# A change to a kernel

A Trainium2 kernel in Tile for eight cores. Each change is traced through the code before it is run; then its result is given, and at the end why.

## The inputs

From the reference program:

~~~python
D_MODEL = 1024
BATCH = 1
SEQ = 256
DEPTH = 2
DEC_BATCH = 1
DEC_SEQ = 256
PAST_LEN = 128
HA = 8
D_NOPE = 64
D_ROPE = 32
D_V = 64
D_CQ = 384
D_C = 256
ROPE_BASE = 10000.0
QB = 128
MLA_SCALE = (D_NOPE + D_ROPE) ** -0.5
HB = 8
KVB = 2
GQ = HB // KVB
HD = 64
WINDOW = 128
WB = 128
WIN_SCALE = HD ** -0.5
NUM_BUCKETS = 32
MAX_DIST = 128
N_GROUPS = 4
EPG = 8
N_EXPERTS = N_GROUPS * EPG
TOP_K = 2
D_EXPERT = 256
MOE_BLK = 256
SPLITS = [D_CQ, D_CQ + D_C, D_CQ + D_C + D_ROPE,
          D_CQ + D_C + D_ROPE + HB * HD,
          D_CQ + D_C + D_ROPE + HB * HD + KVB * HD,
          D_CQ + D_C + D_ROPE + HB * HD + 2 * KVB * HD,
          D_CQ + D_C + D_ROPE + HB * HD + 2 * KVB * HD + D_MODEL]
N_IN = SPLITS[-1] + D_MODEL
EPS = 1e-6
NEG = -1e30
kernel_name = 'hybrid_mla_wingqa_hiermoe_encoder'
_drawn_inputs = setup_float32
def setup_float32(seed: int = 0) -> dict:
    key = jax.random.key(0)
    ks = jax.random.split(key, 24)
    L, D, F, E = DEPTH, D_MODEL, D_EXPERT, N_EXPERTS
    def nrm(k, shape, scale):
        return jax.random.normal(k, shape, jnp.float32) * scale
    return {
        'x_prompt': nrm(ks[0], (BATCH, SEQ, D), 1.0),
        'x_sample': nrm(ks[1], (DEC_BATCH, DEC_SEQ, D), 1.0),
        'rel_bias': nrm(ks[2], (NUM_BUCKETS, HB), 0.5),
        'ln_mix': 1.0 + nrm(ks[3], (L, D), 0.02),
        'w_in': nrm(ks[4], (L, D, N_IN), D ** -0.5),
        'ln_cq': 1.0 + nrm(ks[5], (L, D_CQ), 0.02),
        'ln_ckv': 1.0 + nrm(ks[6], (L, D_C), 0.02),
        'w_uq': nrm(ks[7], (L, D_CQ, HA * (D_NOPE + D_ROPE)), D_CQ ** -0.5),
        'w_ukv': nrm(ks[8], (L, D_C, HA * (D_NOPE + D_V)), D_C ** -0.5),
        'w_oa': nrm(ks[9], (L, HA * D_V, D), (HA * D_V) ** -0.5),
        'sink': nrm(ks[10], (L, HB), 0.5),
        'w_ob': nrm(ks[11], (L, HB * HD, D), (HB * HD) ** -0.5),
        'w_out': nrm(ks[12], (L, D, D), D ** -0.5),
        'ln_ffn': 1.0 + nrm(ks[13], (L, D), 0.02),
        'w_gr': nrm(ks[14], (L, D, N_GROUPS), D ** -0.5),
        'b_gr': nrm(ks[15], (L, N_GROUPS), 0.01),
        'w_er': nrm(ks[16], (L, D, E), D ** -0.5),
        'b_er': nrm(ks[17], (L, E), 0.01),
        'w_gate': nrm(ks[18], (L, E, D, F), D ** -0.5),
        'w_up': nrm(ks[19], (L, E, D, F), D ** -0.5),
        'w_down': nrm(ks[20], (L, E, F, D), F ** -0.5),
        'ln_final': 1.0 + nrm(ks[21], (D,), 0.02),
    }
def setup_float32(seed=0):
    import zlib
    import numpy as np
    out = dict(_drawn_inputs(seed))
    spreads = {}
    factors = {'ln_mix': 3.139,
     'ln_cq': 4.628,
     'sink': 41.064,
     'b_gr': 11.657,
     'ln_final': 20.648,
     'b_er': 3.184}
    for name, (base, spread) in spreads.items():
        noise = np.random.default_rng([zlib.crc32(name.encode()), seed]).standard_normal(out[name].shape)
        drawn = base * np.exp(spread * noise) if base else spread * noise
        out[name] = __import__('jax').numpy.asarray(drawn.astype(out[name].dtype))
    for name, factor in factors.items():
        out[name] = (out[name] * factor).astype(out[name].dtype)
    return out
def setup_inputs():
    return {k: jnp.asarray(v).astype(jnp.bfloat16) for k, v in setup_float32(0).items()}
~~~

## The kernel

This version passes the check below. Parts that the changes do not touch are left out, as marked.

~~~python
import math
import numpy as np
import ml_dtypes
import concourse.bass as bass
import concourse.tile as tile
from concourse import mybir
from concourse.kernels.custom_comms.mesh import tile_mesh_allgather_device, tile_mesh_alltoall_device
BF = mybir.dt.bfloat16
HF = mybir.dt.float16
F32 = mybir.dt.float32
I32 = mybir.dt.int32
ALU = mybir.AluOpType
ACTF = mybir.ActivationFunctionType
AX = mybir.AxisListType
CORES = [list(range(8))]
ALLAX = ("core_a", "core_b", "hbm")
L = 2
EPS = 1e-6
MLA_SCALE = 96 ** -0.5
SLOT = 64
WIN = 4
BIG = 1024.0
NEG = -1e30
C_CQ, C_CKV, C_KR, C_QB, C_KB, C_VB, C_GA, C_GB = 0, 384, 640, 672, 1184, 1312, 1440, 2464
def input_shard_spec():
    return {
        "x_prompt": (None, ("core_b", "hbm"), None),
        "x_sample": (None, ("core_b", "hbm"), None),
        "w_gate": (None, ALLAX, None, None),
        "w_up": (None, ALLAX, None, None),
        "w_down": (None, ALLAX, None, None),
    }
def bc(ap, axis, n):
    shp = list(ap.shape)
    shp[axis] = n
    return ap.broadcast_to(shp)
def _bucket(rel):
    n = np.abs(rel)
    nf = np.maximum(n, 1).astype(np.float32)
    v = np.log(nf / np.float32(8)) / np.float32(math.log(16.0)) * np.float32(8)
    large = np.minimum(8 + v.astype(np.int32), 15)
    return np.where(rel > 0, 16, 0) + np.where(n < 8, n, large)
def _tables():
# ... lines 44 to 51 left out
    cs = np.zeros((4, 32, 2, 64), np.float32)
# ... lines 53 to 69 left out
    cst[:, 384:448] = np.arange(64)[None] - BIG
    return oh, cs.reshape(128, 128), sel.reshape(128, 128), cst
def kernel(tc, ins, outs):
    nc = tc.nc
    PE, V, S, G, SY = nc.tensor, nc.vector, nc.scalar, nc.gpsimd, nc.sync
    oh_np, cs_np, sel_np, cst_np = _tables()
    bf = ml_dtypes.bfloat16
    oh_d = nc.inline_tensor(oh_np.astype(bf), name="c_oh")
    cs_d = nc.inline_tensor(cs_np, name="c_cs")
    sel_d = nc.inline_tensor(sel_np.astype(bf), name="c_sel")
    cst_d = nc.inline_tensor(np.ascontiguousarray(cst_np[:, :384]).astype(np.float16), name="c_cst")
    iota_d = nc.inline_tensor(np.ascontiguousarray(cst_np[:, 384:448]).astype(np.float16), name="c_iota")
    bias_d = nc.dram_tensor("bias_scratch", [8, 320], BF)
    pid = nc.partition_id()
    pb = pid % 4
    ps4 = pid // 4
    from contextlib import ExitStack
    with ExitStack() as es:
# ... lines 88 to 92 left out
        fp_pool = es.enter_context(tc.psum_pool(name="psf", bufs=1))
        es.enter_context(tc.manual_schedule(engines={mybir.EngineType.PE, mybir.EngineType.Activation, mybir.EngineType.DVE}))
        inflight = []
        win_now = [WIN]
        SYNC = mybir.DependencyInfo(mybir.DependencyClass.Sync, mybir.DependencyReason.DATA)
        holds = {}
        def wload(out, in_, hold=None):
            d = SY.dma_start(out=out, in_=in_)
            if hold in holds:
                tc.add_manual_dep(d.ins, holds.pop(hold).name, SYNC, reason="exchange first")
            w = win_now[0]
            if len(inflight) >= w:
                tc.add_manual_dep(d.ins, inflight[-w].name, SYNC, reason="load window")
            inflight.append(d.ins)
        def bank(shape, dt=F32, name="bank"):
            return pp.tile(shape, dt, name=name, tag="bank")
        xa = ap.tile([64, 2, 1024], BF, name="xa", tag="t4", bufs=5)
        SY.dma_start(out=xa[:, 0, :], in_=ins["x_prompt"][0])
        SY.dma_start(out=xa[:, 1, :], in_=ins["x_sample"][0])
        rb = cpool.tile([33, 8], BF, name="rb")
        V.memset(rb[32:33, :], 1.0)
        oht = cpool.tile([33, 320], BF, name="oht")
        cst = cpool.tile([128, 384], HF, name="cst")
        S.dma_start(out=cst[:], in_=cst_d[:, :])
        sel = cpool.tile([64, 2, 64], BF, name="sel")
        S.dma_start(out=sel[:], in_=sel_d[bass.ds(ps4 * 64, 64), :].rearrange("p (a b) -> p a b", a=2))
        gv = cpool.tile([64, 128], BF, name="gv")
        V.memset(gv[:], 0.0)
        S.dma_start(out=gv[0:16, :], in_=ins["ln_mix"].rearrange("l (k p) -> (l k) p", p=128))
        G.dma_start(out=gv[16:22, :], in_=ins["ln_cq"].rearrange("l (k p) -> (l k) p", p=128))
        G.dma_start(out=gv[22:26, :], in_=ins["ln_ckv"].rearrange("l (k p) -> (l k) p", p=128))
        gv2 = cpool.tile([64, 128], BF, name="gv2")
        V.memset(gv2[:], 0.0)
        ones = cpool.tile([128, 128], BF, name="ones")
        V.memset(ones[:], 1.0)
        one32 = cpool.tile([128, 128], F32, name="one32")
        V.memset(one32[:], 1.0)
        mhalf = cpool.tile([128, 1], F32, name="mhalf")
        V.memset(mhalf[:], -0.5)
        warm = cpool.tile([128, 512], BF, name="warm")
        V.memset(warm[:], 0.0)
        wps = fp_pool.tile([128, 512], F32, name="wps")
        def fill(n):
            for _ in range(n):
                PE.matmul(wps[:], lhsT=warm[:, 0:128], rhs=warm[:], start=True, stop=True)
        cstb = cpool.tile([128, 128], BF, name="cstb")
        V.tensor_copy(cstb[:], cst[:, 0:128])
        identb = cstb[:]
        id32 = cpool.tile([128, 128], F32, name="id32")
        V.tensor_copy(id32[:], cst[:, 0:128])
        flipb = cpool.tile([128, 128], BF, name="flipb")
# ... lines 144 to 146 left out
        gain = cpool.tile([128, 2, 64], F32, name="gain")
        bias = cpool.tile([128, 4, 256], BF, name="bias")
        sink8 = cpool.tile([128, 2, 4], F32, name="sink8")
        browb = cpool.tile([128, 2, 36], F32, name="browb")
        fill(12)
        x = ap.tile([128, 8, 64], F32, name="x", tag="x", bufs=2)
        xps = bank([128, 8, 64])
        for k in range(8):
            for m in range(2):
                PE.matmul(xps[:, k, :], lhsT=xa[:, m, k * 128:(k + 1) * 128], rhs=sel[:, m, :], start=(m == 0), stop=(m == 1))
        gps = bank([128, 64], BF)
        PE.transpose(gps[:], gv[:], identb[0:64, 0:64])
        V.tensor_copy(gain[:, 0, :], gps[:])
        bsb = cpool.tile([8, 320], BF, name="bsb")
        def gained(src, K, g0, g1=0):
            xg = ap.tile([128, K, 64], F32, name="xg", tag="t2", bufs=3)
            V.tensor_tensor(xg[:], src, bc(gain[:, g1, g0:g0 + K].rearrange("p (k o) -> p k o", o=1), 2, 64), ALU.mult)
            return xg
        def mean_sq(terms, nfeat, M=64):
            ss = bank([M, 1])
            for i in range(M // 64):
                mmsum(ss[64 * i:64 * i + 64, :], [(t, one32[:, 0:1]) for t in terms])
            nt = ap.tile([M, 4], F32, name="nt", tag="nt", bufs=4)
            return ss, nt
        def diag(y, y2=None):
            dg = ap.tile([64, 64], F32, name="dg", tag="dg", bufs=2)
            if y2 is None:
                V.tensor_scalar(dg[:], id32[0:64, 0:64], y, None, ALU.mult)
            else:
                V.tensor_scalar(dg[:], id32[0:64, 0:64], y, y2, ALU.mult, ALU.mult)
            return dg
        def spread(dg):
            rs_ = bank([128, 1, 64])
            PE.matmul(rs_[:, 0, :], lhsT=one32[0:64, :], rhs=dg[:], start=True, stop=True)
            return rs_
        def mmsum(out, terms, first=True, last=True):
            for n, (a, b) in enumerate(terms):
                PE.matmul(out, lhsT=a, rhs=b, start=(first and n == 0), stop=(last and n == len(terms) - 1))
        keep = {}
        def load_mixer(l):
            win_now[0] = 4 if l == 0 else 3
            win = ins["w_in"][l].rearrange("(k p) n -> p k n", p=128)
            wz = wpool.tile([128, 8, 1440], BF, name="wz")
            for a, b, n in ((C_CKV, C_QB, 2), (C_KB, C_GA, 2), (0, C_CKV, 2), (C_QB, C_KB, 4)):
                for i in range(n):
                    c = slice(8 // n * i, 8 // n * (i + 1))
                    wload(out=wz[:, c, a:b], in_=win[:, c, a:b])
                if l == 0 and a == C_KB:
                    cs = keep["cs"] = cpool.tile([128, 2, 64], F32, name="cs")
                    SY.dma_start(out=cs[96:128], in_=cs_d[bass.ds(pb * 32, 32), :].rearrange("p (a b) -> p a b", a=2))
                    SY.dma_start(out=cs[64:96], in_=cs_d[bass.ds(pb * 32, 32), :].rearrange("p (a b) -> p a b", a=2))
                    SY.dma_start(out=oht[:], in_=oh_d[:, bass.ds(192 - pb * 64, 320)])
                    SY.dma_start(out=rb[0:32, :], in_=ins["rel_bias"][:, :])
            wuq = wpool.tile([128, 3, 8, 128], BF, name="wuq")
            for i in range(3):
                wload(out=wuq[:, i, :, 0:96], in_=ins["w_uq"][l][128 * i:128 * i + 128, :].rearrange("p (h c) -> p h c", c=96), hold="rows")
            wukv = wpool.tile([128, 2, 1024], BF, name="wukv")
            for i in range(2):
                wload(out=wukv[:, i], in_=ins["w_ukv"][l][128 * i:128 * i + 128, :])
            if l == 0:
                sink = keep["sink"] = cpool.tile([128, 2, 4], BF, name="sink")
                for i in range(2):
                    SY.dma_start(
                        out=sink[64 * i:64 * i + 64],
                        in_=bc(ins["sink"][:, 4 * i:4 * i + 4].rearrange("(o l) h -> o l h", o=1), 0, 64),
                    )
            woa = wpool.tile([128, 4, 1024], BF, name="woa")
            wob = wpool.tile([128, 4, 1024], BF, name="wob")
            wout = wpool.tile([128, 8, 1024], BF, name="wout")
            wkr = wpool.tile([128, 8, 64], BF, name="wkr")
            wukT = wpool.tile([64, 2, 8, 128], BF, name="wukT")
            wgs = [mpool.tile([128, 6144], BF, name="wm") for _ in range(3)]
            wgv = [w[:].rearrange("p (k n) -> p k n", n=2048) for w in wgs]
            def load_gate(m):
                for k in range(8):
                    wload(out=wgv[k // 3][:, k % 3, 1024 * m:1024 * m + 1024], in_=win[:, k, C_GA + 1024 * m:C_GA + 1024 * m + 1024], hold="gate")
            def load_ob():
                for i in range(2):
                    wobv = ins["w_ob"][l][256 * i:256 * i + 256, :].rearrange("(j p) n -> p j n", p=64)
                    for j in range(2):
                        wload(out=wob[64 * i:64 * i + 64, 2 * j:2 * j + 2], in_=wobv[:, 2 * j:2 * j + 2])
            def load_oa():
                for i in range(4):
                    wload(out=woa[:, i], in_=ins["w_oa"][l][128 * i:128 * i + 128, :])
                for i in range(8):
                    wload(out=wout[:, i], in_=ins["w_out"][l][128 * i:128 * i + 128, :])
            if l == 0:
                load_gate(0)
                load_ob()
                load_gate(1)
                load_oa()
            else:
                load_ob()
                load_oa()
# ... lines 241 to 243 left out
            if l == 0:
                SY.dma_start(out=gv2[0:16, :], in_=ins["ln_ffn"].rearrange("l (k p) -> (l k) p", p=128))
                SY.dma_start(out=gv2[16:24, :], in_=ins["ln_final"].rearrange("(k p) -> k p", p=128))
                iota = keep["iota"] = cpool.tile([128, 64], HF, name="iota")
                SY.dma_start(out=iota[:], in_=iota_d[:, :])
                brow = keep["brow"] = cpool.tile([1, 2, 36], BF, name="brow")
                wr = keep["wr"] = cpool.tile([128, 2, 8, 36], BF, name="wr")
                for lz in range(L):
                    SY.dma_start(out=brow[:, lz, 0:4], in_=ins["b_gr"][lz:lz + 1, :])
                    SY.dma_start(out=brow[:, lz, 4:36], in_=ins["b_er"][lz:lz + 1, :])
                    SY.dma_start(out=wr[:, lz, :, 0:4], in_=ins["w_gr"][lz].rearrange("(k p) e -> p k e", p=128))
                    SY.dma_start(out=wr[:, lz, :, 4:36], in_=ins["w_er"][lz].rearrange("(k p) e -> p k e", p=128))
            return wz, wkr, wuq, wukv, wukT, woa, wob, wout, wgv
        def load_experts(l):
            ew = []
            for e in range(4):
                wme = mpool.tile([128, 6144], BF, name="wm")
                wgu = wme[:, 0:4096].rearrange("p (k n) -> p k n", k=8)
                wdn = wme[:, 4096:6144].rearrange("p (k n) -> p k n", k=2)
                for i in range(2):
                    c = slice(4 * i, 4 * i + 4)
                    wload(out=wgu[:, c, 0:256], in_=ins["w_gate"][l, e].rearrange("(k p) n -> p k n", p=128)[:, c])
                    wload(out=wgu[:, c, 256:512], in_=ins["w_up"][l, e].rearrange("(k p) n -> p k n", p=128)[:, c])
                for i in range(2):
                    wload(out=wdn[:, i], in_=ins["w_down"][l, e][128 * i:128 * i + 128, :])
                ew.append((wgu, wdn))
            return ew
        def prepare(l):
            wz, wkr, wuq, wukv, wukT = wts[:5]
            V.tensor_copy(wkr[:, :, 0:32], wz[:, :, C_KR:C_KR + 32])
            V.tensor_copy(wkr[:, :, 32:48], wz[:, :, C_KR + 16:C_KR + 32])
            V.tensor_copy(wkr[:, :, 48:64], wz[:, :, C_KR:C_KR + 16])
        def prepare_heads(l):
            wz, wkr, wuq, wukv, wukT = wts[:5]
            for kt in range(3):
                V.tensor_copy(wuq[:, kt, :, 96:112], wuq[:, kt, :, 80:96])
                V.tensor_copy(wuq[:, kt, :, 112:128], wuq[:, kt, :, 64:80])
            for kt in range(2):
                tp = bank([64, 8, 128], BF)
                for hh in range(8):
                    PE.transpose(tp[:, hh, :], wukv[:, kt, 128 * hh:128 * hh + 64], identb)
                S.copy(wukT[:, kt], tp[:])
        wts = load_mixer(0)
        cs, sink, iota, brow, wr = (keep[n] for n in ("cs", "sink", "iota", "brow", "wr"))
        ew = load_experts(0)
        xs = xps
        for l in range(L):
            wz, wkr, wuq, wukv, wukT, woa, wob, wout, wgv = wts
            full = l == 0
            parts = range(2 if full else 1)
            KB, VB, CK, KR = (0, 1, 4, 8) if full else (0, 1, 2, 4)
            NS = 9 if full else 5
            AD = F32 if full else HF
            hg = ap.tile([128, 8, 64], F32, name="xg", tag="t2", bufs=3)
            sq = ap.tile([128, 8, 64], F32, name="sq", tag="t2", bufs=3)
            sr = ap.tile([128, 2, 64], F32, name="sr", tag="sr")
            h = ap.tile([128, 8, 64], HF, name="h", tag="h", bufs=1)
            halves = (slice(0, 4), slice(4, 8))
            for n, c in enumerate(halves):
                S.activation(sq[:, c], xs[:, c], ACTF.Square)
                V.tensor_tensor(hg[:, c], xs[:, c], bc(gain[:, 0, 8 * l + c.start:8 * l + c.stop].rearrange("p (k o) -> p k o", o=1), 2, 64), ALU.mult)
                S.copy(h[:, c], hg[:, c])
            for n, c in enumerate(halves):
                V.tensor_reduce(sr[:, n, :], sq[:, c].rearrange("p k t -> p t k"), AX.X, ALU.add)
            hs = [h]
            if full:
                hl = ap.tile([128, 8, 64], HF, name="hl", tag="hl")
                for c in halves:
                    V.tensor_tensor(hl[:, c], hg[:, c], h[:, c], ALU.subtract)
                hs.append(hl)
            if l == 0:
                S.copy(x[:], xs[:])
                prepare(0)
            def split(dst, src, p=slice(0, 128)):
                if full:
                    S.copy(dst[0], src)
                    V.tensor_tensor(dst[1], src, dst[0], ALU.subtract)
                else:
                    S.copy(dst[0], src)
            def zmm(out, w):
                mmsum(out, [(w(k), hx[:, k, :]) for hx in hs for k in range(8)])
            kvs = ap.tile([128, NS, 64], HF, name="kvs", tag="kvs")
            V.memset(kvs[:, KR, :], 0.0)
            ckv = bank([128, 2, 64])
            for hx in hs:
                for c in halves:
                    for j in range(2):
                        for k in range(c.start, c.stop):
                            PE.matmul(ckv[:, j, :], lhsT=wz[:, k, C_CKV + 128 * j:C_CKV + 128 * j + 128], rhs=hx[:, k, :], start=(hx is h and j == 0 and k == 0), stop=(hx is hs[-1] and j == 1 and k == 7))
            ss, nt0 = mean_sq([sr[:, 0, :], sr[:, 1, :]], 1024)
            V.tensor_scalar(nt0[:, 0:1], ss[:], 1.0 / 1024, EPS, ALU.mult, ALU.add)
            r0 = nt0[:, 1:2]
            G.tensor_tensor(r0, nt0[:, 0:1], mhalf[0:64, :], ALU.pow)
            sqk = ap.tile([128, 2, 64], F32, name="sqk", tag="sqk")
            S.activation(sqk[:], ckv[:], ACTF.Square)
            ckg = ap.tile([128, 2, 64], F32, name="ckg", tag="ckg")
# ... lines 340 to 348 left out
            rbc = ap.tile([128, 1, 64], F32, name="rbc", tag="rbc")
            V.tensor_copy(rbc[:], rp[:])
            csr = ap.tile([128, 2, 64], F32, name="csr", tag="csr")
            V.tensor_tensor(csr[64:128], cs[64:128], bc(rbc[64:128], 1, 2), ALU.mult)
            krt = ap.tile([96, 2, 64], F32, name="krt", tag="krt")
            V.tensor_tensor(krt[64:96, 0, :], kr[64:96], csr[64:96, 0, :], ALU.mult)
            V.tensor_tensor(krt[64:96, 1, :], kr[96:128], csr[96:128, 1, :], ALU.mult)
            if full:
                V.tensor_tensor(krt[64:96, 0, :], krt[64:96, 0, :], krt[64:96, 1, :], ALU.add)
                V.tensor_copy(kvs[64:96, KR, :], krt[64:96, 0, :])
                V.tensor_tensor(kvs[96:128, KR, :], krt[64:96, 0, :], kvs[64:96, KR, :], ALU.subtract)
            else:
                V.tensor_tensor(kvs[64:96, KR, :], krt[64:96, 0, :], krt[64:96, 1, :], ALU.add)
            kvb = bank([128, 2, 64])
            zmm(kvb[:, 0, :], lambda k: wz[:, k, C_KB:C_KB + 128])
            zmm(kvb[:, 1, :], lambda k: wz[:, k, C_VB:C_VB + 128])
            dgk = diag(ntk[:, 1:2], r0)
            kbz = ap.tile([128, 2, 64], F32, name="kbz", tag="kbz")
            V.tensor_tensor(kbz[:] if full else kvs[:, 0:2, :], kvb[:], bc(rbc[:], 1, 2), ALU.mult)
            if full:
                split((kvs[:, 0:2, :], kvs[:, 2:4, :]), kbz[:])
            rk = spread(dgk)
            ckf = ap.tile([128, 2, 64], F32, name="ckf", tag="ckf")
            V.tensor_tensor(ckf[:] if full else kvs[:, CK:CK + 2, :], ckg[:], bc(rk[:], 1, 2), ALU.mult)
            if full:
                split((kvs[:, CK:CK + 2, :], kvs[:, CK + 2:CK + 4, :]), ckf[:])
            kvall = ap.tile([128, 8, 64 * NS], HF, name="kvall", tag="s8", bufs=1)
            tile_mesh_allgather_device(tc, kvall[:], kvs[:].rearrange("p k t -> p (k t)"), "R p f -> S p R f", replica_groups=CORES, stream="m")
            if l == 0:
                bps = bank([8, 320])
                PE.matmul(bps[:], lhsT=rb[:], rhs=oht[:], start=True, stop=True)
                S.copy(bsb[:], bps[:])
                S.dma_start(out=bias_d[:, :], in_=bsb[:])
                biasf = ap.tile([128, 4, 256], BF, name="biasf", tag="t2", bufs=3)
                for i in range(2):
                    src = bias_d[4 * i:4 * i + 4, :]
                    srcap = bass.AP(tensor=src.tensor, offset=4 * i * 320, ap=[[1, 64], [320, 4], [1, 256]])
                    S.dma_start(out=biasf[64 * i:64 * i + 64], in_=srcap)
            cq = bank([128, 3, 64])
            for j in range(3):
                zmm(cq[:, j, :], lambda k: wz[:, k, 128 * j:128 * j + 128])
            if not full:
                hn = ap.tile([128, 8, 64], HF, name="hn", tag="htok")
                V.tensor_tensor(hn[:], hg[:], bc(rbc[:], 1, 8), ALU.mult)
            cqz = ap.tile([128, 3, 64], F32, name="cqz", tag="cqz")
            V.tensor_tensor(cqz[:], cq[:], bc(rbc[:], 1, 3), ALU.mult)
            cqg = ap.tile([128, 3, 64], F32, name="cqg", tag="cqg")
            cqh = ap.tile([128, 2, 3, 64], HF, name="cqh", tag="cqh")
            V.tensor_tensor(cqg[:] if full else cqh[:, 0], cqz[:], bc(gain[:, 0, 16 + 3 * l:19 + 3 * l].rearrange("p (k o) -> p k o", o=1), 2, 64), ALU.mult)
            if full:
                split((cqh[:, 0], cqh[:, 1]), cqg[:])
            sqq = ap.tile([128, 3, 64], F32, name="sqq", tag="sqq")
# ... lines 401 to 403 left out
            for j in range(4):
                for k in range(8):
                    for hx in hs:
                        for i in range(2):
                            PE.matmul(qb[64 * i:64 * i + 64, j, :], lhsT=wzq[:, k, j, i, :], rhs=hx[:, k, :], start=(k == 0 and hx is h), stop=(k == 7 and hx is hs[-1]))
            if l == 0:
                prepare_heads(0)
            qp = bank([128, 8, 64])
            for hh in range(8):
                mmsum(qp[:, hh, :], [(wuq[:, kt, hh, :], cqh[:, q, kt, :]) for q in parts for kt in range(3)])
            ssq, ntq = mean_sq([sqq[:, k, :] for k in range(3)], 384, M=128)
            qbz = ap.tile([128, 4, 64], F32, name="qbz", tag="qbz")
            qbh = ap.tile([128, 2, 4, 64], HF, name="qbh", tag="qbh")
            V.tensor_tensor(qbz[:] if full else qbh[:, 0], qb[:], bc(rbc[:], 1, 4), ALU.mult)
            if full:
                split((qbh[:, 0], qbh[:, 1]), qbz[:])
            qn = ap.tile([128, 2, 8, 64], HF, name="qn", tag="qn")
            split((qn[0:64, 0], qn[0:64, 1]), qp[0:64])
            qr = ap.tile([96, 2, 8, 64], F32, name="qr", tag="t4", bufs=5)
            V.tensor_tensor(qr[64:96, 1], qp[96:128], bc(cs[96:128, 1:2, :], 1, 8), ALU.mult)
            V.tensor_tensor(qr[64:96, 0], qp[64:96], bc(cs[64:96, 0:1, :], 1, 8), ALU.mult)
            if full:
                V.tensor_tensor(qr[64:96, 0], qr[64:96, 0], qr[64:96, 1], ALU.add)
                split((qn[64:96, 0], qn[64:96, 1]), qr[64:96, 0])
                S.copy(qn[96:128, 0], qn[64:96, 0])
            else:
                V.tensor_tensor(qn[64:96, 0], qr[64:96, 0], qr[64:96, 1], ALU.add)
            V.tensor_scalar(ntq[:, 0:1], ssq[:], 1.0 / 384, EPS, ALU.mult, ALU.add)
            rq = ntq[:, 1:2]
# ... lines 433 to 435 left out
            ql = ap.tile([128, 2, 2, 8, 64], HF, name="ql", tag="ql")
            for kt in range(2):
                lp = bank([128, 8, 64])
                for hh in range(8):
                    mmsum(lp[:, hh, :], [(wukT[:, kt, hh, :], qn[0:64, q, hh, :]) for q in parts])
                if full:
                    split((ql[:, 0, kt], ql[:, 1, kt]), lp[:])
                elif kt:
                    V.tensor_copy(ql[:, 0, kt], lp[:])
                else:
                    S.copy(ql[:, 0, kt], lp[:])
            gt = ap.tile([128, 2, 8, 64], F32, name="gt", tag="t4", bufs=5)
            def gates(m):
                gp = bank([128, 8, 64])
                for d in range(8):
                    wd = [wgv[k // 3][:, k % 3, 1024 * m + 128 * d:1024 * m + 128 * d + 128] for k in range(8)]
                    mmsum(gp[:, d, :], [(wd[k], hx[:, k, :]) for hx in (hs if full else [hn]) for k in range(8)])
                if full:
                    V.tensor_tensor(gt[:, m], gp[:], bc(rbc[:], 1, 8), ALU.mult)
                    S.activation(gt[:, m], gt[:, m], ACTF.Tanh, scale=0.5)
                else:
                    S.activation(gt[:, m], gp[:], ACTF.Tanh, scale=0.5)
            if l == 0:
                for jp in range(2):
                    fps = bank([128, 2, 256])
                    PE.matmul(fps[:], lhsT=flipb[:], rhs=biasf[:, 2 * jp:2 * jp + 2, :], start=True, stop=True)
                    S.copy(bias[:, 2 * jp:2 * jp + 2, :], fps[:])
                S.activation(sink8[:], sink[:], ACTF.Copy, scale=8.0)
            gates(0)
            if l:
                gates(1)
            kvv = kvall[:].rearrange("p r (s t) -> p s r t", s=NS)
            kv = ap.tile([128, NS, 4, 64], HF, name="kv", tag="kv")
            for a, b in ((0, CK), (CK, NS)):
                V.tensor_copy(kv[:, a:b], kvv[:, a:b, bass.ds(ps4 * 4, 4), :])
            def kvf(sl, p=slice(0, 128)):
                return kv[p, sl].rearrange("p r t -> p (r t)")
            sps = [[], []]
            for jp in range(2):
                sp = bank([128, 2, 256])
                PE.matmul(sp[:], lhsT=identb, rhs=bias[:, 2 * jp:2 * jp + 2, :], start=True, stop=False)
                for jj in range(2):
                    j = 2 * jp + jj
                    for t, (qx, sl) in enumerate(((0, KB), (1, KB), (0, KB + 2)) if full else ((0, KB),)):
                        for i in range(2):
                            q = slice(64 * i, 64 * i + 64)
                            PE.matmul(sp[q, jj, :], lhsT=qbh[q, qx, j, :], rhs=kvf(sl, q), start=False, stop=(jj == 1 and t == (2 if full else 0)))
                sps[1].append(sp)
            for jp in range(2):
                sp = bank([128, 2, 256])
                for jj in range(2):
                    j = 2 * jp + jj
                    pair = slice(2 * j, 2 * j + 2)
                    terms = [(ql[:, qx, kt, pair, :], kvf(sl + kt)) for qx, sl in (((0, CK), (1, CK), (0, CK + 2)) if full else ((0, CK),)) for kt in range(2)]
                    if full:
                        terms += [(qn[64:128, 0, pair, :], kvf(KR, slice(64, 128))), (qn[64:96, 1, pair, :], kvf(KR, slice(64, 96)))]
                    else:
                        terms.append((qn[64:96, 0, pair, :], kvf(KR, slice(64, 96))))
                    mmsum(sp[:, jj, :], [(a.rearrange("p h t -> p (h t)"), b) for a, b in terms])
                sps[0].append(sp)
            vbp = bank([128, 2, 128])
            for t in range(2):
                mmsum(vbp[:, t, :], [(kvf(VB + 2 * q)[:, 128 * t:128 * t + 128], ident) for q in parts])
            vps = []
            wv = wukv[:].rearrange("p k (h c) -> p k h c", c=128)
            for t in range(2):
                vp = bank([128, 512])
                mmsum(vp[:], [(kvf(CK + 2 * q + kt)[:, 128 * t:128 * t + 128], wv[:, kt, :, 64:128]) for q in parts for kt in range(2)])
                vps.append(vp)
            Pb = ap.tile([128, 2, 4, 256], AD, name="P", tag="r8", bufs=1)
            class Soft:
                def __init__(s, br):
                    s.br = br
                    s.P = Pb[:, br]
                    s.mx = ap.tile([128, 4], F32, name="mx", tag="mx", bufs=2)
                    s.nm = ap.tile([128, 4], F32, name="nm", tag="nm", bufs=2)
                    s.den = ap.tile([128, 4], F32, name="den", tag="den", bufs=2)
                    s.dgp = ap.tile([128, 4, 128], AD, name="dgp", tag="t2", bufs=3)
                def half(s, jp):
                    c = slice(2 * jp, 2 * jp + 2)
                    scale = 0.125 if s.br else sca
                    V.tensor_reduce(s.mx[:, c], sps[s.br][jp][:], AX.X, ALU.max)
                    if s.br:
                        V.tensor_tensor(s.mx[:, c], s.mx[:, c], sink8[:, l, c], ALU.max)
                        V.tensor_scalar(s.nm[:, c], s.mx[:, c], -0.125, None, ALU.mult)
                    else:
                        V.tensor_scalar(s.nm[:, c], s.mx[:, c], sca, -1.0, ALU.mult, ALU.mult)
                    for j in (2 * jp, 2 * jp + 1):
                        S.activation(s.P[:, j, :], sps[s.br][jp][:, j % 2, :], ACTF.Exp, bias=s.nm[:, j:j + 1], scale=scale, accum_out=s.den[:, j:j + 1])
                def sinks(s):
                    s.ds = ap.tile([128, 4], F32, name="ds_", tag="ds_")
                    V.tensor_tensor(s.ds[:], sink8[:, l, :], s.mx[:], ALU.subtract)
                    S.activation(s.ds[:], s.ds[:], ACTF.Exp, scale=0.125)
                def norm(s):
                    if s.br:
                        V.tensor_tensor(s.den[:], s.den[:], s.ds[:], ALU.add)
                    V.reciprocal(s.den[:], s.den[:])
                    for j in range(4):
                        V.tensor_scalar(s.dgp[:, j, :], id32[:] if full else ident, s.den[:, j:j + 1], None, ALU.mult)
                def turn(s):
                    PT = ap.tile([128, 2, 4, 128], AD, name="PT", tag="t4", bufs=5)
                    for kt in range(2):
                        ptp = bank([128, 4, 128])
                        for j in range(4):
                            PE.matmul(ptp[:, j, :], lhsT=s.P[:, j, 128 * kt:128 * kt + 128], rhs=s.dgp[:, j, :], start=True, stop=True)
                        if kt:
                            V.tensor_copy(PT[:, kt], ptp[:])
                        else:
                            S.copy(PT[:, kt], ptp[:])
                    return PT
            mt = ap.tile([128, 2, 8, 64], F32, name="mt", tag="t4", bufs=5)
            def weigh(br, PT):
                op = bank([128, 4, 64])
                for j in range(4):
                    for i in range(2):
                        hh = 2 * j + i
                        c = slice(64 * i, 64 * i + 64)
                        mmsum(op[c, j, :], [(va[:, kt, hh * 64:hh * 64 + 64] if br == 0 else vb[:, kt, c], PT[:, kt, j, c]) for kt in range(2)])
                o = ap.tile([128, 2, 4, 64], HF, name="o", tag="o", bufs=2)
                split((o[:, 0], o[:, 1]), op[:])
                return o
            parts_ = parts
            def project(m, w, o, np_):
                for p in range(np_):
                    n = 8 // np_
                    yp = bank([128, n, 64])
                    for d in range(n):
                        dd = 128 * (p * n + d)
                        mmsum(yp[:, d, :], [(w[:, j, dd:dd + 128], o[:, q, j, :]) for q in parts_ for j in range(4)])
                    c = slice(p * n, p * n + n)
                    V.scalar_tensor_tensor(mt[:, m, c], gt[:, m, c], 1.0, yp[:], ALU.add, ALU.mult)
            sb, sa = Soft(1), Soft(0)
            sb.half(0)
            sb.half(1)
            sb.sinks()
            sa.half(0)
            vb = ap.tile([128, 2, 128], AD, name="vb", tag="vb")
            V.tensor_copy(vb[:], vbp[:])
            sb.norm()
            sa.half(1)
            va = ap.tile([128, 2, 512], AD, name="va", tag="t4", bufs=5)
            V.tensor_copy(va[:, 0], vps[0][:])
            S.copy(va[:, 1], vps[1][:])
            PTb = sb.turn()
            if l == 0:
                gates(1)
            sa.norm()
            ob = weigh(1, PTb)
            PTa = sa.turn()
            project(1, wob, ob, 1)
            oa = weigh(0, PTa)
            project(0, woa, oa, 2)
            mg = ap.tile([128, 2, 8, 64], HF, name="mg", tag="mg")
            xo = [bank([128, 4, 64]) for _ in range(2)]
            if l == 0:
                gps = bank([128, 64], BF)
                PE.transpose(gps[:], gv2[:], identb[0:64, 0:64])
                V.tensor_copy(gain[:, 1, :], gps[:])
                bps2 = bank([128, 2, 36])
                PE.matmul(bps2[:], lhsT=ones[0:1, :], rhs=brow[:], start=True, stop=True)
                V.tensor_copy(browb[:], bps2[:])
            for n, c in enumerate(halves):
                if full:
                    mgt = ap.tile([128, 4, 64], F32, name="mgt", tag="qbz")
                    V.tensor_tensor(mgt[:], mt[:, 0, c], mt[:, 1, c], ALU.add)
                    split((mg[:, 0, c], mg[:, 1, c]), mgt[:])
                else:
                    V.tensor_tensor(mg[:, 0, c], mt[:, 0, c], mt[:, 1, c], ALU.add)
                for q in parts:
                    for d in range(8):
                        for k in range(c.start, c.stop):
                            PE.matmul(xo[d // 4][:, d % 4, :], lhsT=wout[:, k, 128 * d:128 * d + 128], rhs=mg[:, q, k, :], start=(n == 0 and q == 0 and d % 4 == 0 and k == 0), stop=(n == 1 and q == parts[-1] and d % 4 == 3 and k == 7))
            fill(6)
            x1 = ap.tile([128, 8, 64], F32, name="x1", tag="x", bufs=2)
            for n, c in enumerate(halves):
                V.scalar_tensor_tensor(x1[:, c], xo[n][:], 0.5, x[:, c], ALU.mult, ALU.add)
            def token_major(src, g0, dt_):
                f = gained(src, 8, g0, 1)
                sq = ap.tile([128, 8, 64], BF, name="sqb", tag="ql")
                G.tensor_tensor(sq[:], src, src, ALU.mult)
                hi = ap.tile([128, 8, 64], HF, name="h2", tag="h", bufs=1)
                S.copy(hi[:], f[:])
                htp = bank([128, 4, 128], HF)
                for k in range(8):
                    PE.transpose(htp[64 * (k // 4):64 * (k // 4) + 64, k % 4, :], hi[:, k, :], ident)
                ss = bank([128, 1])
                for i in range(2):
                    mmsum(ss[64 * i:64 * i + 64, :], [(sq[:, k, :], ones[:, 0:1]) for k in range(8)])
                sv = ap.tile([128, 2], F32, name="sv", tag="sv")
# ... lines 625 to 628 left out
            def scaled(htp, ry, dt_):
                tok = ap.tile([128, 512], dt_, name="tok", tag="htok")
                V.tensor_scalar(tok[:], htp[:].rearrange("p k c -> p (k c)"), ry, None, ALU.mult)
                return tok
            htp, h2f, h2, ry = token_major(x1[:], 8 * l, HF)
            h2l = ap.tile([128, 8, 64], HF, name="h2l", tag="hl")
            V.tensor_tensor(h2l[:], h2f[:], h2[:], ALU.subtract)
            htok = scaled(htp, ry, HF)
            h2all = ap.tile([128, 2, 8, 256], HF, name="h2all", tag="r8", bufs=1)
            def gather_tokens(c):
                tile_mesh_allgather_device(tc, h2all[:, c], htok[:, 256 * c:256 * c + 256], "R p f -> S p R f", replica_groups=CORES, stream="mn"[c])
            gather_tokens(0)
            lg = bank([128, 36])
            for i in range(2):
                mmsum(lg[64 * i:64 * i + 64, :], [(hx[:, k, :], wr[:, l, k, :]) for hx in (h2, h2l) for k in range(8)])
            fill(18)
            lgs = ap.tile([128, 36], F32, name="lgs", tag="lgs")
            V.scalar_tensor_tensor(lgs[:], lg[:], ry, browb[:, l, :], ALU.mult, ALU.add)
            st = ap.tile([128, 16], F32, name="st", tag="st")
            m8 = ap.tile([128, 8], F32, name="m8", tag="m8")
            gm = ap.tile([128, 4], F32, name="gm", tag="gm")
            em = ap.tile([128, 32], F32, name="em", tag="em")
            pe_ = ap.tile([128, 32], F32, name="pe_", tag="pe_")
            ge = ap.tile([128, 4], F32, name="ge", tag="ge")
# ... lines 653 to 660 left out
            gt_ = ap.tile([128, 32], F32, name="gt_", tag="gt_")
# ... lines 662 to 664 left out
            gout = ap.tile([128, 8, 4], F32, name="gout", tag="gout")
            V.tensor_scalar(gout[:].rearrange("p r e -> p (r e)"), gt_[:], st[:, 6:7], None, ALU.mult)
            gin = ap.tile([128, 8, 4], F32, name="gin", tag="gin")
            tile_mesh_alltoall_device(tc, gin[:], gout[:], replica_groups=CORES, stream="g")
            gather_tokens(1)
            mask = ap.tile([128, 8, 4], HF, name="mask", tag="mask")
            V.tensor_scalar(mask[:], gin[:], 0.0, None, ALU.is_gt)
            gb = ap.tile([128, 8, 4], HF, name="gb", tag="gb")
# ... lines 673 to 677 left out
            posm = ap.tile([128, 8, 4], HF, name="posm", tag="posm")
            V.scalar_tensor_tensor(posm[:], mask[:], -BIG, pos[:], ALU.mult, ALU.add)
            fill(5)
            oh = ap.tile([128, 8, 4, 64], HF, name="oh", tag="t4", bufs=5)
# ... lines 682 to 688 left out
            xe = ap.tile([128, 8, 256], HF, name="xe", tag="t4", bufs=5)
# ... lines 690 to 699 left out
            for e in range(4):
                wgu, wdn = ew[e]
                if e % 2 == 0:
                    hm = ap.tile([128, 2, 2, 64], HF, name="hm", tag="hm", bufs=2)
# ... lines 704 to 707 left out
                th = ap.tile([128, 2, 64], F32, name="th", tag="th", bufs=2)
# ... lines 709 to 715 left out
            gsb = ap.tile([128, 2], F32, name="gsb", tag="gsb")
# ... lines 717 to 721 left out
            ohT = ap.tile([128, 2, 512], HF, name="ohT", tag="t2", bufs=3)
            V.tensor_copy(ohT[:], otp[:].rearrange("p a r t -> p a (r t)"))
            y = ap.tile([128, 2, 1024], HF, name="y", tag="t4", bufs=5)
            def down(c, pr):
                yp = bank([128, 512])
                for f in range(2):
                    for i in range(2):
                        PE.matmul(yp[64 * i:64 * i + 64, :], lhsT=hms[pr][:, i, f, :], rhs=ew[2 * pr + i][1][:, f, 512 * c:512 * c + 512], start=(f == 0), stop=(f == 1))
                if pr:
                    S.activation(y[:, pr, 512 * c:512 * c + 512], yp[:], ACTF.Copy, scale=gsb[:, pr:pr + 1])
                else:
                    V.tensor_scalar(y[:, pr, 512 * c:512 * c + 512], yp[:], gsb[:, pr:pr + 1], None, ALU.mult)
            mrs = []
            msb = ap.tile([128, 2, 8, 4, 64], HF, name="msb", tag="s8", bufs=1)
            mrb = ap.tile([128, 2, 8, 256], HF, name="mrb", tag="r8", bufs=1)
# ... lines 737 to 761 left out
            x2 = ap.tile([128, 8, 64], F32, name="x2", tag="x", bufs=2)
# ... lines 763 to 769 left out
        fall = ap.tile([128, 8, 512], BF, name="fall", tag="r8", bufs=1)
# ... lines 771 to 776 left out
~~~

## The check

Each version is built for the chip and then run in the instruction-level simulator with its race detector on. The run must end, and the outputs must be finite and agree with the reference within bounds. A version can fail by a data race, a semaphore race, a deadlock, NaN or inf, wrong values, a read of memory that it has not written, or a refusal by the build. The simulator fills memory that was never written with NaN and refuses most reads of bytes that still belong to an earlier tile. Tile gives a tile its slot at its first write; tiles of one tag take their slots in the order in which the code first writes them, while other ready work may be reordered; a deadlock over slots is found when the kernel is built.

## Change 1, to the kernel above

~~~diff
--- before.py
+++ after.py
@@ -119,6 +119,8 @@
         gv = cpool.tile([64, 128], BF, name="gv")
         V.memset(gv[:], 0.0)
         S.dma_start(out=gv[0:16, :], in_=ins["ln_mix"].rearrange("l (k p) -> (l k) p", p=128))
+        G.dma_start(out=rb[0:32, :], in_=ins["rel_bias"][:, :])
+        G.dma_start(out=oht[:], in_=oh_d[:, bass.ds(192 - pb * 64, 320)])
         G.dma_start(out=gv[16:22, :], in_=ins["ln_cq"].rearrange("l (k p) -> (l k) p", p=128))
         G.dma_start(out=gv[22:26, :], in_=ins["ln_ckv"].rearrange("l (k p) -> (l k) p", p=128))
         gv2 = cpool.tile([64, 128], BF, name="gv2")
@@ -158,6 +160,8 @@
         PE.transpose(gps[:], gv[:], identb[0:64, 0:64])
         V.tensor_copy(gain[:, 0, :], gps[:])
         bsb = cpool.tile([8, 320], BF, name="bsb")
+        bps = bank([8, 320])
+        PE.matmul(bps[:], lhsT=rb[:], rhs=oht[:], start=True, stop=True)
         def gained(src, K, g0, g1=0):
             xg = ap.tile([128, K, 64], F32, name="xg", tag="t2", bufs=3)
             V.tensor_tensor(xg[:], src, bc(gain[:, g1, g0:g0 + K].rearrange("p (k o) -> p k o", o=1), 2, 64), ALU.mult)
@@ -195,8 +199,6 @@
                     cs = keep["cs"] = cpool.tile([128, 2, 64], F32, name="cs")
                     SY.dma_start(out=cs[96:128], in_=cs_d[bass.ds(pb * 32, 32), :].rearrange("p (a b) -> p a b", a=2))
                     SY.dma_start(out=cs[64:96], in_=cs_d[bass.ds(pb * 32, 32), :].rearrange("p (a b) -> p a b", a=2))
-                    SY.dma_start(out=oht[:], in_=oh_d[:, bass.ds(192 - pb * 64, 320)])
-                    SY.dma_start(out=rb[0:32, :], in_=ins["rel_bias"][:, :])
             wuq = wpool.tile([128, 3, 8, 128], BF, name="wuq")
             for i in range(3):
                 wload(out=wuq[:, i, :, 0:96], in_=ins["w_uq"][l][128 * i:128 * i + 128, :].rearrange("p (h c) -> p h c", c=96), hold="rows")
@@ -204,6 +206,11 @@
             for i in range(2):
                 wload(out=wukv[:, i], in_=ins["w_ukv"][l][128 * i:128 * i + 128, :])
             if l == 0:
+                biasf = keep["biasf"] = ap.tile([128, 4, 256], BF, name="biasf", tag="t2", bufs=3)
+                for i in range(2):
+                    src = bias_d[4 * i:4 * i + 4, :]
+                    srcap = bass.AP(tensor=src.tensor, offset=4 * i * 320, ap=[[1, 64], [320, 4], [1, 256]])
+                    SY.dma_start(out=biasf[64 * i:64 * i + 64], in_=srcap)
                 sink = keep["sink"] = cpool.tile([128, 2, 4], BF, name="sink")
                 for i in range(2):
                     SY.dma_start(
@@ -283,8 +290,10 @@
                 for hh in range(8):
                     PE.transpose(tp[:, hh, :], wukv[:, kt, 128 * hh:128 * hh + 64], identb)
                 S.copy(wukT[:, kt], tp[:])
+        V.tensor_copy(bsb[:], bps[:])
+        G.dma_start(out=bias_d[:, :], in_=bsb[:])
         wts = load_mixer(0)
-        cs, sink, iota, brow, wr = (keep[n] for n in ("cs", "sink", "iota", "brow", "wr"))
+        cs, biasf, sink, iota, brow, wr = (keep[n] for n in ("cs", "biasf", "sink", "iota", "brow", "wr"))
         ew = load_experts(0)
         xs = xps
         for l in range(L):
@@ -374,16 +383,6 @@
                 split((kvs[:, CK:CK + 2, :], kvs[:, CK + 2:CK + 4, :]), ckf[:])
             kvall = ap.tile([128, 8, 64 * NS], HF, name="kvall", tag="s8", bufs=1)
             tile_mesh_allgather_device(tc, kvall[:], kvs[:].rearrange("p k t -> p (k t)"), "R p f -> S p R f", replica_groups=CORES, stream="m")
-            if l == 0:
-                bps = bank([8, 320])
-                PE.matmul(bps[:], lhsT=rb[:], rhs=oht[:], start=True, stop=True)
-                S.copy(bsb[:], bps[:])
-                S.dma_start(out=bias_d[:, :], in_=bsb[:])
-                biasf = ap.tile([128, 4, 256], BF, name="biasf", tag="t2", bufs=3)
-                for i in range(2):
-                    src = bias_d[4 * i:4 * i + 4, :]
-                    srcap = bass.AP(tensor=src.tensor, offset=4 * i * 320, ap=[[1, 64], [320, 4], [1, 256]])
-                    S.dma_start(out=biasf[64 * i:64 * i + 64], in_=srcap)
             cq = bank([128, 3, 64])
             for j in range(3):
                 zmm(cq[:, j, :], lambda k: wz[:, k, 128 * j:128 * j + 128])
@@ -418,6 +417,7 @@
             if full:
                 split((qbh[:, 0], qbh[:, 1]), qbz[:])
             qn = ap.tile([128, 2, 8, 64], HF, name="qn", tag="qn")
+            V.memset(qn[96:128, parts[-1]], 0.0)
             split((qn[0:64, 0], qn[0:64, 1]), qp[0:64])
             qr = ap.tile([96, 2, 8, 64], F32, name="qr", tag="t4", bufs=5)
             V.tensor_tensor(qr[64:96, 1], qp[96:128], bc(cs[96:128, 1:2, :], 1, 8), ALU.mult)
@@ -461,8 +461,8 @@
                     PE.matmul(fps[:], lhsT=flipb[:], rhs=biasf[:, 2 * jp:2 * jp + 2, :], start=True, stop=True)
                     S.copy(bias[:, 2 * jp:2 * jp + 2, :], fps[:])
                 S.activation(sink8[:], sink[:], ACTF.Copy, scale=8.0)
-            gates(0)
             if l:
+                gates(0)
                 gates(1)
             kvv = kvall[:].rearrange("p r (s t) -> p s r t", s=NS)
             kv = ap.tile([128, NS, 4, 64], HF, name="kv", tag="kv")
@@ -487,10 +487,7 @@
                     j = 2 * jp + jj
                     pair = slice(2 * j, 2 * j + 2)
                     terms = [(ql[:, qx, kt, pair, :], kvf(sl + kt)) for qx, sl in (((0, CK), (1, CK), (0, CK + 2)) if full else ((0, CK),)) for kt in range(2)]
-                    if full:
-                        terms += [(qn[64:128, 0, pair, :], kvf(KR, slice(64, 128))), (qn[64:96, 1, pair, :], kvf(KR, slice(64, 96)))]
-                    else:
-                        terms.append((qn[64:96, 0, pair, :], kvf(KR, slice(64, 96))))
+                    terms += [(qn[:, q, pair, :], kvf(KR)) for q in parts]
                     mmsum(sp[:, jj, :], [(a.rearrange("p h t -> p (h t)"), b) for a, b in terms])
                 sps[0].append(sp)
             vbp = bank([128, 2, 128])
@@ -576,11 +573,13 @@
             va = ap.tile([128, 2, 512], AD, name="va", tag="t4", bufs=5)
             V.tensor_copy(va[:, 0], vps[0][:])
             S.copy(va[:, 1], vps[1][:])
+            if l == 0:
+                gates(0)
             PTb = sb.turn()
-            if l == 0:
-                gates(1)
             sa.norm()
             ob = weigh(1, PTb)
+            if l == 0:
+                gates(1)
             PTa = sa.turn()
             project(1, wob, ob, 1)
             oa = weigh(0, PTa)
~~~

### Trace

1. The hunks, in order.
 - H1: two `G.dma_start` into `rb[0:32]` and `oht`, placed beside the `gv` loads (constant pool, Pool queue, register `pb`).
 - H2: `bps = bank([8, 320])` and its matmul move up to just after the `gain` copy (PSUM tag "bank").
 - H3: the old SY loads of `oht` and `rb` go.
 - H4: `biasf` (tag "t2", 3 slots) is created in `load_mixer` for l == 0 and filled by two SY DMAs from `bias_d`.
 - H5: the `bsb` copy moves to V and the `bias_d` store to G, both before `load_mixer(0)`; `biasf` is taken out of `keep`.
 - H6: the old block after the all-gather goes.
 - H7: `V.memset(qn[96:128, parts[-1]], 0.0)`.
 - H8 and H10: in layer 0, `gates(0)` moves after the `va` copies and `gates(1)` after `weigh(1, PTb)` (tags "bank", "t4").
 - H9: the rope terms become `(qn[:, q, pair, :], kvf(KR))` for q in parts, with 128 contraction rows.

2. H1. Writers of `rb`: `V.memset(rb[32:33, :], 1.0)` covers row 32 and the DMA rows 0 to 31, which makes 33 rows. `oht` is 33 x 320, and the slice `bass.ds(192 - pb * 64, 320)` is the one used before. Is `pb` usable on Pool? It comes from `nc.partition_id()`, and expressions of that value already feed SY (`cs_d`), S (`sel_d`) and V (`bass.ds(ps4 * 4, 4)`), so it is not bound to one engine. Source and tile were already moved without a cast on SY, and a plain load is legal on the software path. No printed line forbids it.

3. H2. `PE.matmul(bps[:], lhsT=rb[:], rhs=oht[:], start=True, stop=True)`: K = 33, M = 8, N = 320. Output is 320 x 4 = 1280 bytes, within a 2 KiB bank, as the Trainium skill's PSUM page requires. Both operands are written in trace order before it. Live banks here are `xps`, `gps` and `bps`; `xps` lives until the `x` copy in layer 0, and `gps` goes after the `gain` copy. Can `bps` be kept from release? Its only reader is `V.tensor_copy(bsb[:], bps[:])`, the next V instruction traced after the `gain` copy, and it needs only this matmul. It is freed early, and the later point in the layer needs one bank fewer than before.

4. H4 and H5, order over DRAM. Execution of the Python: the function bodies between are only definitions, then `V.tensor_copy(bsb[:], bps[:])`, `G.dma_start(out=bias_d[:, :], in_=bsb[:])`, then `load_mixer(0)` with `SY.dma_start(out=biasf[64 * i:64 * i + 64], in_=srcap)`. So the store is traced before the loads. Previously both were on the S queue; now they are on G and SY. Does that remove an order? The Trainium skill's DMA page says a shared queue does not order a read after a write at all; the completion semaphore must be waited on. The old S-S pair therefore could be right only through a tracked dependency on `bias_d`, and that dependency follows the tensor: `srcap` is built on `src.tensor`. What remains is whether the detector had accepted the old pair for queue order alone, which no printed line shows. This is the riskiest place of the bias move, but no line makes it a fault.
 Range: i = 1 begins at 1280, and its last element is 1280 + 63 + 960 + 255 = 2558, below 2560.

5. Can the SY wait in step 4 close a cycle? The loads need the G store, which needs `bsb`, `bps`, then `rb` and `oht` (Pool loads) and PE order before it: `fill(12)`, the `xps` matmuls on `xa` (the first SY DMAs) and `sel`, and the `gps` transpose on `gv`. Every one is fed by a DMA traced before `load_mixer`. V before the copy needs `cst` and `gps`. Nothing waits on a load queued behind `biasf`. Later SY weight loads are only delayed. The load window counts only `wload` calls, so `inflight` is unchanged. The G store waits on V and leads no Pool work that V or PE needed for `bsb`. No cycle forms.

6. Tag "t2" with 3 slots. Layer 0 first writes formerly ran `hg`, `sq`, `biasf`; now `biasf`, `hg`, `sq`. All three fit at once. `sq` ends with the `sr` reductions, and `hg` ends in layer 0 with `V.tensor_tensor(hl[:, c], hg[:, c], h[:, c], ALU.subtract)`. `biasf` ends with the two `fps` matmuls, before `sb.norm()` first writes a `dgp`. So the two `dgp` tiles find slots, then the `f` of `token_major`. Each is at most 2048 bytes per partition. A further t2 user in the unprinted lines 340 to 348 would still find the slot of `sq`.

7. H7 and H9, bytes. Layer 0, parts = 0, 1: q = 0 rows 0-63 come from `split(... qp[0:64])`, 64-95 from the second split, and 96-127 from `S.copy(qn[96:128, 0], qn[64:96, 0])`. For q = 1, rows 0-95 come from the same splits, and 96-127 from the memset since `parts[-1]` is 1. Layer 1, parts = 0: rows 0-63 are from split, 64-95 from the sum, 96-127 from the memset since `parts[-1]` is 0. Every row read is written. The memset sits in partitions 96-127 on an SBUF tile, so it is legal on V.

8. H9, values. `V.memset(kvs[:, KR, :], 0.0)` runs in both layers over all 128 rows, and rows 0-63 of KR get no other printed write; the all-gather carries all 128 rows, and `kv` copies `kvv[:, a:b, ...]` on all of them. Do the 64 new rows add anything? They multiply a finite half-precision `qn` by 0. Layer 0, q = 0: high q times high k in 64-95, plus high q (the copy) times the k residual in 96-127. q = 1: low q times high k, plus 0 times the residual. Those are the same three products as the old terms. Layer 1: 64-95 as before, 96-127 zero by zero. Operand shapes: stationary 128 x 128, moving 128 x 256. The chain keeps one start and one stop. The sum is unchanged.

9. H8 and H10, gates. Layer 0 PE order is now scores, `vbp`, `vps`, `gates(0)`, `turn` of b, `weigh(1)`, `gates(1)`, `turn` of a. Reads of `gt`: `project(1, ...)` reads `gt[:, 1]`, after `gates(1)`; `project(0, ...)` reads `gt[:, 0]`, after `gates(0)`. Layer 1 runs both under `if l:` as before. Inputs `h` and `hl` stay: their slots are next written by `h2` and `h2l`, after `project`. `rbc` is still live.

10. PSUM around step 9. At the peak the scores take 4 banks, `vbp` 1 and `vps` 2: 7, with `gp` no longer ahead of them. `gates(0)` then needs one bank, which `sb.half` frees without needing a gate result. V order is halves, `vb`, norm, halves, `va`, then the `gt` product, so `gp` waits only on earlier V and S work. Before `gates(1)`, `weigh` has split its bank. PE waits forward on nothing.

11. Tag "t4" with 5 slots, layer 0: formerly `xa`, `qr`, `gt`, `va`, PTb, PTa, `mt`; now `xa`, `qr`, `va`, `gt`, PTb, PTa, `mt`. `xa` ends with `xps` and `qr` with the `qn` splits. So PTa takes a free slot and `mt` another; the peak is `va`, `gt`, PTb, PTa, `mt`, which is five. The later `oh`, `xe` and `y` find them released.

12. Weights for the moved gates. SY order is gate 0, ob, gate 1, oa, with the expert tiles afterwards. Expert loads may wait for `wgv` to be released, and `gates(1)` needs only loads queued before them. The bank of weights is merely held longer. The few lines left out of `load_mixer` (241-243) are not guessed at.

13. Weighing. No certain fault was met. The riskiest new access is the cross-queue read of `bias_d`, closed by the traced order of step 4 and by the old pair having had no order from its shared queue either; second is the full 128-row rope read, closed by the two memsets and the splits. The forecast is that the version should pass, with the residue resting on the DRAM dependency.

Verdict before the run: it passes the check (chance of passing: 82 in 100).

### Result

The version passed the check.

## Why change 1 passed

A near version read memory that it had not written, or went out of bounds:

~~~text
concourse.bass_interp.WorkerFailure: Worker process crashed during simulation: 1 (exit code 1), 2 (exit code 1), 3 (exit code 1), 4 (exit code 1), 5 (exit code 1), 6 (exit code 1), 7 (exit code 1), 8 (exit code 1)
Worker 1 raised RuntimeError: Attempt to read data for sbuf tensor bsb_192 (id: 25) accessed memory that's uninitialized
(The other workers' errors are in this exception's `raised`, and on stderr.)
~~~

From that version to this one:

~~~diff
--- before.py
+++ after.py
@@ -291,4 +291,5 @@
                     PE.transpose(tp[:, hh, :], wukv[:, kt, 128 * hh:128 * hh + 64], identb)
                 S.copy(wukT[:, kt], tp[:])
+        V.tensor_copy(bsb[:], bps[:])
         G.dma_start(out=bias_d[:, :], in_=bsb[:])
         wts = load_mixer(0)
@@ -314,6 +315,4 @@
             for n, c in enumerate(halves):
                 V.tensor_reduce(sr[:, n, :], sq[:, c].rearrange("p k t -> p t k"), AX.X, ALU.add)
-            if l == 0:
-                S.copy(bsb[:], bps[:])
             hs = [h]
             if full:
~~~

The change moves the bias chain, up to the `bias_d` store, ahead of `load_mixer(0)` and puts the `biasf` loads inside that call, so each producer must be traced before its reader. Tile derives an ordering from the accesses already traced, so a write that comes later cannot feed an earlier read.

The link that the near version broke is `bsb`. Here `PE.matmul(bps[:], lhsT=rb[:], rhs=oht[:], start=True, stop=True)` comes first. Then `V.tensor_copy(bsb[:], bps[:])` stands directly before `G.dma_start(out=bias_d[:, :], in_=bsb[:])`, and `load_mixer(0)` loads `biasf` from `bias_d`.

The near version had `S.copy(bsb[:], bps[:])` inside the layer loop under `if l == 0:`, after the store had been traced. The store therefore read a tile with no earlier writer, and the message names exactly that: "sbuf tensor bsb_192 ... accessed memory that's uninitialized". The two versions differ only in where that copy stands and in its engine, V instead of S. The deciding rule, that in the simulator a DMA may not read an SBUF tile that was never written, comes from the check and the message.

The wider rope product holds through `V.memset(qn[96:128, parts[-1]], 0.0)`, the split into `qn[0:64]` and `V.memset(kvs[:, KR, :], 0.0)`, which together leave every added row written. Chip behaviour: not run.

The trace in hindsight. The forecast was right. Step 4 decided it by setting the `bsb` copy before the store and the store before the `biasf` loads, though step 13 ranked the `bias_d` crossing from G to SY as riskiest rather than `bsb`.

Step 5 is false in "Nothing waits on a load queued behind `biasf`": `sink`, `woa`, `wob`, `wout` and the gate weights are queued there and layer 0 reads them. What holds is that the chain up to `bsb` needs none of them. Its "Every one is fed by a DMA" is also loose: `fill(12)` reads only `warm`, which a memset writes.

Step 6 has the first writes of `hg` and `sq` in the wrong order: `S.activation(sq[:, c], xs[:, c], ACTF.Square)` comes before the write of `hg`, which changes nothing because three slots hold all three tiles. Step 11 overcounts its peak: `weigh(1, PTb)` is the last reader of `PTb` and comes before `PTa` is first written, so four of the tiles it names are live at once, not five.

Step 6 also guesses at unprinted t2 users, and steps 10 and 12 rest on pool depths that are not printed. The pass settles, for the simulator, the `bias_d` doubt and the slot order.

To carry over. When a store to DRAM scratch is hoisted ahead of a load phase, check that the copy filling its source tile is hoisted in front of it too, in the order the code traces.
